# A change to a kernel

A Trainium2 kernel in raw Bass. Each change is traced through the code before it is run; then its result is given, and at the end why.

## The inputs

From the reference program:

~~~python
D_MODEL = 1024
BATCH = 1
SEQ = 512
DEPTH = 2
GRID_W = 64
CTX_LEN = 256
EPS = 1e-6
POOL_WINDOWS = (2, 4, 8, 16)
POOL_GROUPS = len(POOL_WINDOWS)
POOL_GROUP_DIM = D_MODEL // 8
POOL_WIDTH = POOL_GROUPS * POOL_GROUP_DIM
SGU_HEADS = 4
SGU_HEAD_DIM = D_MODEL // 8
SGU_WIDTH = SGU_HEADS * SGU_HEAD_DIM
CHUNK = 128
AB_IN = 2 * POOL_WIDTH + 3 * SGU_WIDTH
AB_MIX = POOL_WIDTH + SGU_WIDTH
FNET_HEADS = 4
FNET_HEAD_DIM = D_MODEL // 8
FNET_WIDTH = FNET_HEADS * FNET_HEAD_DIM
MLA_HEADS = 8
QK_NOPE = 64
QK_ROPE = 32
V_DIM = 64
Q_LORA = D_MODEL // 4
KV_LORA = D_MODEL // 8
MLA_WIDTH = MLA_HEADS * V_DIM
CD_IN = 2 * FNET_WIDTH + Q_LORA + KV_LORA + QK_ROPE + MLA_WIDTH
CD_MIX = FNET_WIDTH + MLA_WIDTH
ROPE_AXIS = QK_ROPE // 2
ROPE_BASE = 10000.0
Q_BLOCK = 128
ALPHA = (2 * DEPTH) ** 0.25
BETA = (8 * DEPTH) ** -0.25
N_EVEN = (DEPTH + 1) // 2
N_ODD = DEPTH // 2
CHUNK_2 = 64
HEAD_DIM = 64
N_HEADS_TOTAL = D_MODEL // HEAD_DIM
N_HEADS_B = N_HEADS_TOTAL // 4
def setup_inputs(seed=0):
    out = dict(first_inputs(seed))
    for name, value in second_inputs(seed + 1).items():
        if name != "x":
            out[name + "_2"] = value
    return out
def setup_inputs(seed=0):
    import zlib
    import numpy as np
    out = dict(_drawn_inputs(seed))
    spreads = {}
    factors = {'ctx': 8.0,
     'c_ctx': 5.279,
     'ab_b_mod': 8.0,
     'ab_pool_scale': 8.0,
     'ab_sgu_b': 8.0,
     'cd_b_mod': 8.0,
     'cd_q_norm': 8.0,
     'cd_kv_norm': 8.0,
     'cd_w_q_up': 6.632,
     'diff_lambda_k1_2': 8.0,
     'rel_bias_2': 2.681}
    for name, (base, spread) in spreads.items():
        noise = np.random.default_rng([zlib.crc32(name.encode()), seed]).standard_normal(out[name].shape)
        drawn = base * np.exp(spread * noise) if base else spread * noise
        out[name] = __import__('jax').numpy.asarray(drawn.astype(out[name].dtype))
    for name, factor in factors.items():
        out[name] = (out[name] * factor).astype(out[name].dtype)
    return out
~~~

## The kernel

This version passes the check below. Parts that the changes do not touch are left out, as marked.

~~~python
from contextlib import ExitStack
import math
import numpy as np
import concourse.bass as bass
from concourse import mybir
F32 = mybir.dt.float32
F32R = mybir.dt.float32r
ACT = mybir.ActivationFunctionType
ALU = mybir.AluOpType
AX = mybir.AxisListType
P = 128
D = 1024
KT = D // P
L = 512
LC = 256
LA = L + LC
NT = L // P
NC = LC // P
# ... lines 19 to 23 left out
HALO = 8
# ... lines 25 to 29 left out
NEG = -1e30
CAP = 44.0
CW = 256
RANGES = ((0, L), (L, LC))
HALVES = ((0, L // 2), (L // 2, L // 2))
PAD_OFF = (HALO, 2 * HALO + L)
# ... lines 36 to 42 left out
LATENTS, LATENT_Q, LATENT_N = 1024, 256, 416
# ... lines 44 to 49 left out
LATE_MOD = [("ab_w_mod", c0) for c0 in range(2 * D, 3 * D, CW)] + [("cd_w_mod", c0) for c0 in range(0, 3 * D, CW)]
TAIL = 4
FAST_FROM = 2
FAST_ORDER = ((1, "A11", "a"), (6, "S2", "b"), (5, "S1", "c"), (7, "S3", "b"), (2, "A12", "a"), (3, "S4", "c"), (4, "A22", "b"))
FAST_PLACE = {"A11": 0, "A12": 1, "A22": 2, "S1": 3, "S2": 4, "S3": 5, "S4": 6}
STARTS = {0: 0, 1: 512, 3: 896, 2: 1024}
ROWS = {t: STARTS[NT - 1 - t] for t in range(NT)}
# ... lines 57 to 70 stand in the diff
    else:
        AB_STEPS.append(("split", (2, 3, 4, 5, 8, 9)[_i]))
# ... lines 73 to 80 stand in the diff
AB_MID = [(kind, g, r) for kind in ("pool", "sgu") for r in range(2) for g in range(4)]
AB_TAIL = [("norm", "ab_x", 0), ("norm", "ab_x", 1), ("turn", "ab_x", 0), ("norm", "ab_x", 2), ("turn", "ab_x", 1), ("norm", "ab_x", 3),
           ("turn", "ab_x", 2), ("turn", "ab_x", 3), ("norm", "ab_c", 0), ("norm", "ab_c", 1)]
class Signal:
    def __init__(self, sem, step=1):
        self.sem, self.step, self.count, self.values = sem, step, 0, {}
    def mark(self, event):
        self.count += self.step
        self.values[event] = self.count
        return self.sem, self.step
    def __getitem__(self, event):
        return self.sem, self.values.get(event, 1)
    def top(self):
        return self.sem, max(1, self.count, *self.values.values(), 1)
# ... lines 95 to 99 left out
class Ring:
    def __init__(self, slots):
        self.slots, self.at = list(slots), 0
    def take(self):
        self.at += 1
        return self.slots[(self.at - 1) % len(self.slots)]
    def take_pair(self):
        if self.at % 2:
            self.take()
        b = self.take()
        self.take()
        return b
# ... lines 112 to 116 left out
    for ch in (6, 0, 7, 1, 2, 3, 4, 5, 8, 9):
# ... lines 118 to 120 left out
    for ch, columns in enumerate(CD_CHUNKS):
# ... lines 122 to 142 left out
def mix_streams():
# ... lines 144 to 149 left out
    for letter, both in (("a", "band_pair"), ("d", "diff_quad")):
        single = streams[letter]
        streams[letter] = [step for i in range(0, len(single), 2) for step in [(both, *single[i][1:]), *single[i:i + 2]]]
    for letter, both, items in (("c", "band_value_pair", bands), ("g", "diff_value_pair", diffs)):
# ... lines 154 to 171 left out
    for letter, name, n in (("m", "assemble_norm", NT), ("l", "assemble_gain", NT), ("y", "out_end", NT), ("q", "square", NT - 1), ("r", "turn", NT - 1)):
# ... lines 173 to 193 left out
    at = {letter: iter([step for step in steps if engine in MIX_ENGINES[step[0]].split()]) for letter, steps in mix_streams().items()}
    order = [next(at[letter]) for letter in MIX_LETTERS[engine]]
    assert all(next(rest, None) is None for rest in at.values())
# ... lines 197 to 202 left out
def build(nc, A, out):
    ctx = ExitStack()
    names = [0]
    def sb(scope, name, shape, dt=F32):
        names[0] += 1
        return scope.enter_context(nc.sbuf_tensor(f"{name}_{names[0]}", shape, dt))
    with ctx:
        signals = []
        def signal(name, step=1):
            signals.append(Signal(ctx.enter_context(nc.semaphore(name)), step))
# ... lines 213 to 218 stand in the diff
        pool_w_landed, sgu_w_landed, sgu_b_landed = (signal(f"{n}_landed", 16) for n in ("pool_w", "sgu_w", "sgu_b"))
        pre_g_landed = signal("pre_g_landed", 16)
        count_landed, post_g_landed = signal("inv_count_landed", 16), signal("post_g_landed", 16)
        g_row_landed, b_row_landed = signal("g_row_landed", 16), signal("b_row_landed", 16)
# ... lines 223 to 226 left out
        psum_full = signal("psum_full")
        w_hi_made, silu_c_made, mod_row_made = signal("w_hi_made"), signal("silu_c_made"), signal("mod_row_made")
        scaled_act, h_hi_made, ab_kept = signal("scaled_by_act"), signal("h_hi_made"), signal("ab_kept")
# ... lines 230 to 240 left out
        scale_made, part_made, h_lo_made = signal("one_plus_scale_made"), signal("scaled_by_dve"), signal("h_lo_made")
# ... lines 242 to 254 left out
        bank_of, freed = {}, {}
        psum = ctx.enter_context(nc.psum_tensor("psum", [P, 8 * BANK], F32))
        def bank(b, n=BANK, off=0):
            return psum[:, b * BANK + off:b * BANK + off + n]
        def full(event, n=BANK, off=0):
            return bank(bank_of.get(event, 0), n, off)
        def rows(event, p0, p1, n=BANK, off=0):
# ... lines 262 to 276 left out
        main_hi = sb(ctx, "h_hi", [P, KT, L], F32R)
        main_lo = sb(ctx, "h_lo", [P, KT, L], F32R)
# ... lines 279 to 288 left out
        ctx_hi, ctx_lo = sb(ctx_parts, "ctx_hi", [P, KT, LC], F32R), sb(ctx_parts, "ctx_lo", [P, KT, LC], F32R)
# ... lines 290 to 299 left out
        mod_ab = sb(first, "mod", [P, 24, 2])
        mod_cd = sb(first, "mod_odd", [P, 24, 2])
        scale1 = sb(first, "one_plus_scale", [P, KT, 2])
# ... lines 303 to 305 left out
        ctx_scope, ab = ExitStack(), ExitStack()
        CTX = sb(ctx_scope, "CTX", [P, NC, D])
        x_turned = X[:, :, :].rearrange("p q (j n) -> p (q j) n", j=2)
        ctx_turned = CTX[:, :, :].rearrange("p q (j n) -> p (q j) n", j=4)
# ... lines 310 to 312 left out
        pooled_in = sb(ab, "pool_in", [P, 4, HALO * 3 + LA])
# ... lines 314 to 324 left out
        late_w = [t[:, 0:3, :].rearrange("p a b -> p (a b)")[:, 0:KT * CW].rearrange("p (k n) -> p k n", n=CW) for t in (u_gated, silu_ga)]
# ... lines 326 to 395 left out
        turned = {"a": [work[0], work[1]], "b": [work[2], pre_g[:, L:D]]}
# ... lines 397 to 409 left out
        values = {0: ((v_a, 0, 0, 256),), 1: ((v_a, 256, 0, P), (v_c, 0, P, P)), 2: ((v_c, P, 0, 256),), 3: ((v_b, 0, 0, 256),)}
# ... lines 411 to 414 left out
        def tokens(h, k, off, n):
            return h[0][:, k, off:off + n] if off < L else h[1][:, k, off - L:off - L + n]
        h_hi, h_lo = (main_hi, ctx_hi), (main_lo, ctx_lo)
# ... lines 418 to 456 left out
        def weights(key):
            nk, n = shape_of(CHUNK[key])
            return [t[:, 0:nk * n].rearrange("p (k n) -> p k n", k=nk) for t in split_tiles(key)]
# ... lines 460 to 480 left out
        def rows_of(hd):
            return slice(32 * ROPE_AT[hd % 4], 32 * ROPE_AT[hd % 4] + 32)
        def v_place(ch, t):
            return CW * (t % 2) if ch == 6 else 0
        def mod_turn_of(n):
# ... lines 486 to 492 stand in the diff
        work_order += [("ct", c, h) for c in range(NC) for h in range(2)]
        work_order += [("latents", t) for t in range(6)]
        work_order += [("rope", "kr"), ("rope", 0), ("rope", 1)] + [("fnet", g) for g in range(4)]
        work_order += [("attn", t) for t in range(NT)] + [("lnw", "cd", t, h) for t in range(NT) for h in range(2)]
        work_number = {event: i for i, event in enumerate(work_order)}
        def work_tile(event):
            return work[work_number[event] % 3]
        def work_free(event):
            i = work_number[event] - 3
            if i < 0:
                return consts_set["half"]
            was = work_order[i]
            if was[0] == "gb":
                return u_gated_made[was]
            if was[0] == "lnw":
                return residual[was]
            if was[0] == "latents":
                return psum_full["kvt", was[1]]
            if was[0] == "rope":
                return rope_step[was]
            return h_lo_made[was]
# ... lines 514 to 518 left out
        def sync_program(sp):
            loaded = [0]
            def raws_to(end):
                while loaded[0] < min(end + 1, len(PLAN)):
# ... lines 523 to 525 left out
                    if kind == "rows":
                        src = A[name][layer][c0:c0 + 2 * P, :]
                    elif kind == "latents":
                        src = A[name][layer][c0:c0 + L, LATENTS:LATENTS + LATENT_N]
                    elif kind == "pieces":
                        src = A[name][layer][:, c0[-1][0]:c0[-1][0] + c0[-1][1]]
                    elif name == "ab_w_in":
                        src = None
                    else:
                        src = A[name][layer][:, c0:c0 + n]
# ... lines 536 to 546 left out
                    src = A["l_ab_w_in"][c0 // CW].rearrange("p (k n) -> p k n", k=KT) if src is None else src.rearrange("(k p) n -> p k n", p=P)
                    sp.dma_start(dst, src).then_inc(*raw_landed[c % 2].mark(c))
                    loaded[0] += 1
            def mod_chunk(w, c0):
                return A["l_" + w][c0 // CW].rearrange("p (k n) -> p k n", k=KT)
            sp.dma_start(cols[:, :], A["l_columns"]).then_inc(*cols_landed.mark("all"))
            sp.dma_start(ident[:, :], A["k_ident"]).then_inc(*ident_landed.mark("all"))
            for p in range(4):
                for n in (p, p + 4):
                    sp.dma_start(mod_w[n][:, :, :], mod_chunk("ab_w_mod", n * CW)).then_inc(*mod_landed[n].mark(n))
# ... lines 557 to 570 stand in the diff
                before = m - 1 if m > 12 else m - 3
                sp.wait_ge(*psum_full["modp", 8 + before if m > 2 else 7])
                w, c0 = LATE_MOD[m]
                sp.dma_start(late_w[s], mod_chunk(w, c0)).then_inc(*late_landed[s].mark(m))
# ... lines 575 to 606 left out
            sp.wait_ge(*h_lo_made["sgu", 3, 1])
            sp.dma_start(ab_g[:, :], A["ab_ln_g"][0].partition_broadcast(P)).then_inc(*g_row_landed.mark("ab"))
            sp.dma_start(ab_b[:, :], A["ab_ln_b"][0].partition_broadcast(P)).then_inc(*b_row_landed.mark("ab"))
# ... lines 610 to 631 left out
            sp.wait_ge(*h_lo_made["attn", NT - 1])
# ... lines 633 to 646 left out
            for layer in range(DEPTH):
                for s in (("ffn", 1, layer), ("mix", layer), ("ffn", 2, layer)):
# ... lines 649 to 653 left out
                    if s[0] == "mix":
# ... lines 655 to 666 left out
                        sp.wait_ge(*weighed["sum", s, 4 * NT - 1])
# ... lines 668 to 677 left out
        def tensor_program(pe):
            holder = {}
            rot = Ring(range(8))
            def claim(b, event):
                if b in holder:
                    pe.wait_ge(*freed.get(holder[b], (psum_full.sem, 1)))
                holder[b] = event
                bank_of[event] = b
                return b
            def done(m, event):
                m.then_inc(*psum_full.mark(event))
            def mm(o, lhsT, rhs, start, stop):
                return pe.matmul(o, lhsT, rhs, start=start, stop=stop, skip_group_check=True)
            def mm3(o, st_hi, st_lo, mv_hi, mv_lo, start, stop):
                mm(o, st_hi, mv_hi, start, False)
                mm(o, st_hi, mv_lo, False, False)
                return mm(o, st_lo, mv_hi, False, stop)
# ... lines 695 to 697 left out
            def end(key):
                psum_full.values["used", key] = psum_full.count
# ... lines 700 to 711 left out
            def mod_product(n, w, b=None):
                event = ("modp", n)
                b = claim(rot.take() if b is None else b, event)
                for k in range(KT):
                    p0 = 32 * (k % 4)
                    m = mm(psum[p0:p0 + 32, b * BANK:b * BANK + CW], silu_c[:, k, :], w[:, k, :], k < 4, k > KT - 5)
                done(m, event)
            def mod_turn(n, b=None):
                event = ("modt", n)
                b = claim(rot.take() if b is None else b, event)
                pe.wait_ge(*mod_row_made[n])
                for j in range(2):
                    m = pe.transpose(bank(b, P, P * j), mod_row[mod_turn_of(n) % 2][:, j * P:(j + 1) * P], ident[:, :])
                done(m, event)
            def turn(kind, t, src, banks=None):
                for h in range(2):
                    b = claim(banks[h] if banks else rot.take(), (kind, t, h))
                    for k in range(4):
                        m = pe.transpose(bank(b, P, k * P), src[:, (4 * h + k) * P:(4 * h + k + 1) * P], ident[:, :])
                    done(m, (kind, t, h))
            def gate_row(event, mod, h, s):
                b = claim(rot.take(), event)
                pe.wait_ge(*mod_made[11 if mod is mod_ab else 23])
# ... lines 735 to 791 left out
            def keep_busy(n):
                for _ in range(n):
                    mm(bank(7, P), ones[:, :], ones[:, :], True, True)
            def first_mods(p):
# ... lines 796 to 800 left out
                for n in (p, p + 4):
                    mod_turn(n, 4 + n // 4)
            def values_part(p):
                if p < 2:
                    pe.wait_ge(*w_lo_made[("ab_in", 6), "first"] if p == 0 else w_lo_made["ab_in", 6])
                w = weights(("ab_in", 6))
                for k in (2 * p, 2 * p + 1):
                    pe.wait_ge(*h_lo_made["xs", p, k % 2])
                    for t in range(NT):
                        if k == t % 2 == 0:
                            claim(t // 2, ("v", 6, t + 1))
# ... lines 812 to 817 stand in the diff
                w = weights(("ab_in", 0))
                for j in range(2):
                    event = ("ab", 0, j, 0)
                    if p == 0:
                        claim(2 + j, event)
                    for k in (2 * p, 2 * p + 1):
                        m = mm3(full(event), w[0][:, k, j * P:(j + 1) * P], w[1][:, k, j * P:(j + 1) * P], main_hi[:, k, :], main_lo[:, k, :],
                                k == 0, k == KT - 1)
                    if p == 3:
                        done(m, event)
            pe.wait_ge(*ident_landed["all"])
# ... lines 829 to 885 stand in the diff
                    end(("ab_in", step[1]))
                    if step[1] == 7:
                        ring = rot
            mid = Ring([4, 5, 6, 7])
            def pool_group(g, r):
                off, n = RANGES[r]
                b = claim(mid.take(), ("pool", g, r))
                done(mm(bank(b, n), pool_w[:, g, :], pooled_in[:, g, PAD_OFF[r]:PAD_OFF[r] + n], True, True), ("pool", g, r))
# ... lines 894 to 899 left out
            def ab_ready(k):
                pe.wait_ge(*h_lo_made[("pool", k, 0) if k < 4 else ("sgu", k - 4, 0)])
# ... lines 902 to 951 left out
            pe.wait_ge(*h_lo_made["sgu", 3, 1])
# ... lines 953 to 988 left out
            pe.wait_ge(*h_lo_made["xo", NT - 1, 1])
            for ch in range(8):
                w = begin(("cd_in", ch))
                if ch == 4:
                    pe.wait_ge(*h_lo_made["ct", NC - 1, 1])
# ... lines 994 to 1195 left out
            def mixing(layer, before):
# ... lines 1197 to 1218 left out
                for step in MIX_ORDER["pe"]:
# ... lines 1220 to 1304 left out
                    elif kind == "stick_turn":
# ... lines 1306 to 1308 left out
                        pe.wait_ge(*stick_step["weights", s, h])
# ... lines 1310 to 1313 left out
                    elif kind == "stick_value_pair":
# ... lines 1315 to 1317 left out
                        pe.wait_ge(*stick_step["turned", s, h, 2])
                        pe.wait_ge(*stick_step["turned", s, h + 1, 2])
# ... lines 1320 to 1361 left out
        def scalar_program(act):
            def spare_free(key):
                s = key[0]
                if s == "ab_out":
                    act.wait_ge(*h_lo_made["pool", 3, 1])
# ... lines 1367 to 1369 left out
                elif s[0] == "mix":
                    act.wait_ge(*h_lo_made["stick", s, 2])
                else:
                    act.wait_ge(*psum_full["chunk", s, 2 * (slot_of[key] - 2) + 1])
            def split_hi(key):
# ... lines 1375 to 1381 left out
                act.activation(split_tiles(key)[0][:, 0:nk * n], raw[c % 2][:, 0:nk * n], ACT.Copy).then_inc(*w_hi_made.mark(key))
# ... lines 1383 to 1385 left out
            def split_first(key, rest):
                c, at = CHUNK[key], slice(2 * CW, KT * CW) if rest else slice(0, 2 * CW)
                act.wait_ge(*raw_landed[c % 2][c])
                act.activation(split_tiles(key)[0][:, at], raw[c % 2][:, at], ACT.Copy).then_inc(*w_hi_made.mark(key if rest else (key, "first")))
            def split_piece(c, i):
# ... lines 1391 to 1395 left out
                act.activation(split_tiles(key)[0][:, at], raw[CHUNK[key] % 2][:, at], ACT.Copy).then_inc(*w_hi_made.mark((key, i)))
            def copy(o, event, src, kept, name=None, func=ACT.Copy, **kw):
                act.wait_ge(*psum_full[event])
                act.activation(o, src, func, **kw).then_inc(*kept.mark(name or event))
                freed[event] = kept[name or event]
# ... lines 1401 to 1405 left out
            def mod_copy(n):
                i = mod_turn_of(n)
                if i > 1:
                    act.wait_ge(*psum_full["modt", i - 2 if i > 9 else MOD_FIRST[i - 2]])
                event = ("modp", n)
                copy(mod_row[i % 2][:, :], event, full(event, CW), mod_row_made, n)
            def turn(kind, t, hi, off, scale, shift):
# ... lines 1413 to 1426 stand in the diff
                wv = work_tile(event)[:, :].rearrange("p (k n) -> p k n", k=4)
                act.wait_ge(*part_made["sum", event])
                act.activation(tokens(hi, slice(4, 8), off, P), wv, ACT.Copy).then_inc(*h_hi_made.mark(event))
            def split_hi_of(event, o, src, ready):
                act.wait_ge(*ready)
                act.activation(o, src, ACT.Copy).then_inc(*h_hi_made.mark(event))
            def gate_copy(event, s, h):
                copy(gate_rows[:, s, h * BANK:(h + 1) * BANK], event, full(event), gate_row_made)
            def normalize(s, t, tile):
                act.wait_ge(*residual["ln_bias", s, t])
                i = {"ab_x": 0, "ab_c": 4, "cd": 6}[s] + t
                act.activation(tile, tile, ACT.Identity, scale=stat("ln", i, 14, 15), bias=stat("ln", i, 15, 16)).then_inc(*normed.mark((s, t)))
            def turn_square(s, t):
# ... lines 1440 to 1442 left out
                act.activation(wide[1][:, :], X[:, t, :], ACT.Square, scale=D ** -0.5,
                               accum_out=stat("turn", t, 0, 1)).then_inc(*squared.mark(("turn", s, t)))
            def turn_hi(s, t):
                for h in range(2):
                    event = ("rt", s, t, h)
                    act.wait_ge(*psum_full[event])
                    act.activation(main_hi[:, 4 * h:4 * h + 4, t * P:(t + 1) * P], full(event).rearrange("p (k n) -> p k n", k=4),
                                   ACT.Copy).then_inc(*h_hi_made.mark(event))
# ... lines 1451 to 1493 left out
            def features(p):
                event, k = ("xs", p, 0), 2 * p
                w = work_tile(event)
                act.wait_ge(*work_free(event))
                act.wait_ge(*scale_made["ab", p])
                act.wait_ge(*x_landed[p]["turned"])
                act.activation(w[:, :], x_turned[:, k, :], ACT.Identity, scale=scale1[:, k, 0:1], bias=mod_ab[:, k, 0:1]).then_inc(*scaled_act.mark(event))
                act.wait_ge(*scaled_act[event])
                act.activation(main_hi[:, k, :], w[:, :], ACT.Copy).then_inc(*h_hi_made.mark(event))
# ... lines 1503 to 1508 stand in the diff
                if p == 0:
                    split_first(("ab_in", 6), False)
                features(p)
                if p == 0:
# ... lines 1513 to 1531 stand in the diff
                    _, ch, j, r = step
                    off, n = RANGES[r]
                    g, event = 2 * (ch % 2) + j, ("ab", ch, j, r)
# ... lines 1535 to 1541 stand in the diff
                        copy(u_gated[:, g, off:off + n], event, full(event, n), ab_kept)
                    else:
                        act.wait_ge(*work_free(("gb", ch, j, r)))
                        copy(work_tile(("gb", ch, j, r))[:, 0:n], event, full(event, n), gb_silu, func=ACT.Silu)
            for event in AB_MID:
# ... lines 1547 to 1550 left out
                split_hi_of(event, tokens(h_hi, g + 4 * (kind == "sgu"), off, n), work_tile(event)[:, 0:n], part_made[event])
# ... lines 1552 to 1564 left out
            for ch in range(8):
# ... lines 1566 to 1569 left out
                if ch == 5:
                    for t in range(6):
                        w = work_tile(("latents", t))
                        act.wait_ge(*work_free(("latents", t)))
# ... lines 1574 to 1603 left out
            for hd in range(4):
# ... lines 1605 to 1608 left out
                if hd == 1:
                    act.wait_ge(*rope_step["rope", "kr"])
                    for i in range(4):
                        at = rows_of(i)
                        act.activation(kT[i][at, :], krT[at, :], ACT.Copy).then_inc(*keys_shared.mark(i))
# ... lines 1614 to 1682 left out
            def ffn(f, layer, before, more):
# ... lines 1684 to 1694 left out
                def hi_blocks(key, name):
                    if name == "A1":
# ... lines 1697 to 1699 left out
                        src = raw[CHUNK[key] % 2][:, :].rearrange("p (k n) -> p k n", k=KT)[:, :, 0:P]
                    else:
                        dst, src = fast_weights(key, "A22")[0], fast_block(key, 1, 1)
                    act.activation(dst, src, ACT.Copy).then_inc(*w_hi_made.mark((key, name)))
                def hi_mixed(key, name):
                    act.wait_ge(*(fast_first if name in ("S1", "S2") else fast_mixed)[key, name])
                    dst, _, src = fast_weights(key, name)
# ... lines 1707 to 1764 left out
            def mixing(layer, before):
                s = ("mix", layer)
                def put(c0, half_, off, n):
                    dst, scale = feature[c0]
# ... lines 1769 to 1777 left out
                for step in MIX_ORDER["act"]:
# ... lines 1779 to 1805 left out
                    elif kind == "diff_scores":
                        _, i, h, t = step
                        for mp in range(2):
                            w = (map1 if mp else map0)[i % 2][:, 0:(t + 1) * P]
                            act.wait_ge(*maxed["b", s, i, mp])
                            act.activation(w, w, ACT.Exp, bias=stat("diff", i, mp, mp + 1), scale=-1.0, accum_out=stat("diff", i, 2 + mp, 3 + mp)).then_inc(
# ... lines 1812 to 1818 left out
                    elif kind == "stick_log":
# ... lines 1820 to 1826 left out
                        act.activation(soft[:, :], soft[:, :], ACT.Ln, bias=1.0).then_inc(*stick_step.mark(("log", s, h)))
                    elif kind == "stick_exp":
# ... lines 1829 to 1831 left out
                        act.activation(z[:, :], z[:, :], ACT.Exp).then_inc(*stick_step.mark(("weights", s, h)))
# ... lines 1833 to 1841 left out
                    elif kind == "stick_split":
                        i = step[1]
                        act.wait_ge(*stick_step["values", s, 2 * i])
                        act.wait_ge(*stick_step["values", s, 2 * i + 1])
                        if i == 0:
                            act.wait_ge(*psum_full["used", ("mix_in", layer, len(MIX_CHUNKS) - 1)])
                        act.activation(main_hi[:, 5 + i, :], q_c[:, i, :], ACT.Copy).then_inc(*h_hi_made.mark(("stick", s, i)))
# ... lines 1849 to 1874 left out
        def vector_program(dve):
# ... lines 1876 to 1903 left out
            def split_lo_of(event, o, src, hi):
                dve.wait_ge(*h_hi_made[event])
                dve.tensor_tensor(o, src, hi.bitcast(F32), ALU.subtract).then_inc(*h_lo_made.mark(event))
            def bias_variance(event, a, scale, weight=1.0):
                dve.tensor_scalar(a, a, scale / weight ** 2, EPS / weight ** 2, ALU.mult, ALU.add).then_inc(*biased.mark(event))
            dve.memset(silu_c[:, :, :], 0.0).then_inc(*silu_zeroed.mark("all"))
            def mod_turn(n):
                dst, name, ch = mods(n)
                event = ("modt", n)
                if n == 0:
                    dve.wait_ge(*cols_landed["all"])
                dve.wait_ge(*psum_full[event])
                out_ = dst[:, 2 * ch:2 * ch + 2, :]
                for j in range(2):
                    m = dve.tensor_reduce(dst[:, 2 * ch + j, :], full(event, P, P * j).rearrange("p (g c) -> p c g", g=4)[:, 0:2, :], AX.X, ALU.add)
                m.then_inc(*mod_made.mark(("sum", n)))
                freed[event] = mod_made["sum", n]
                dve.wait_ge(*mod_made["sum", n])
                dve.tensor_tensor(out_, out_, col(name, 2 * ch, 2).unsqueeze(2).broadcast_to([P, 2, 2]), ALU.add).then_inc(*mod_made.mark(n))
            def turn(kind, t, hi, lo, off, scale, shift):
# ... lines 1924 to 1936 stand in the diff
                    ks = slice(4 * h, 4 * h + 4)
                    split_lo_of(event, tokens(lo, ks, off, P), work_tile(event)[:, :].rearrange("p (k n) -> p k n", k=4), tokens(hi, ks, off, P))
            def layer_norm(s, t, tile, grow, g_row):
                event, y = ("y", s, t), psum[:, y_bank(s, t) * BANK:(y_bank(s, t) + 2) * BANK]
                if s == "cd":
                    dve.wait_ge(*ln_made["ab_x", t])
                else:
                    dve.wait_ge(*(x_landed[t] if s == "ab_x" else ctx_landed)["all"])
# ... lines 1945 to 1950 left out
                for h in range(2):
                    w, sl = work_tile(("lnw", s, t, h)), slice(h * BANK, (h + 1) * BANK)
                    dve.wait_ge(*work_free(("lnw", s, t, h)))
# ... lines 1954 to 1984 left out
            def turn_scale(s, t):
                if t == 0:
                    dve.wait_ge(*pre_g_landed[s])
                dve.wait_ge(*rsqrt_made["turn", s, t])
                dve.scalar_tensor_tensor(out=wide[1][:, :], in0=X[:, t, :], scalar=stat("turn", t, 2, 3), in1=pre_g[:, :], op0=ALU.mult,
                                         op1=ALU.mult).then_inc(*residual.mark(("scaled", s, t)))
# ... lines 1991 to 2049 left out
            def features(p):
# ... lines 2051 to 2053 left out
                dve.tensor_scalar(scale1[:, 2 * p:2 * p + 2, :], mod_ab[:, 8 + 2 * p:10 + 2 * p, :], 1.0, None, ALU.add).then_inc(*scale_made.mark(("ab", p)))
                event, k = ("xs", p, 1), 2 * p + 1
                w = work_tile(event)
                dve.wait_ge(*work_free(event))
                dve.wait_ge(*x_landed[p]["turned"])
                dve.wait_ge(*scale_made["ab", p])
                dve.tensor_scalar(w[:, :], x_turned[:, k, :], scale1[:, k, 0:1], mod_ab[:, k, 0:1], ALU.mult, ALU.add).then_inc(*part_made.mark(("sum", event)))
                if p == 0:
                    split_first(("ab_in", 6), False)
                dve.wait_ge(*part_made["sum", event])
                for j in range(2):
                    split_lo_of(("xs", p, j), main_lo[:, 2 * p + j, :], work_tile(("xs", p, j))[:, :], main_hi[:, 2 * p + j, :])
                if p == 0:
# ... lines 2067 to 2075 stand in the diff
                dve.wait_ge(*psum_full["v", 7, t])
                for i, ps in zip(heads, places):
                    m = dve.bn_stats(stat("v", i, 0, 6), ps)
                m.then_inc(*v_stats.mark((t, 0)))
                dve.wait_ge(*v_stats[t, 0])
                for i in heads:
                    m = dve.bn_aggr(stat("v", i, 6, 8), stat("v", i, 0, 6))
                m.then_inc(*v_stats.mark((t, 1)))
                dve.wait_ge(*v_stats[t, 1])
                bias_variance(("v", t), v_stat(t, 7), 1.0)
                dve.wait_ge(*rsqrt_made["v", t])
                for hd, i, ps in zip(range(4), heads, places):
# ... lines 2088 to 2114 stand in the diff
                        dve.tensor_tensor(u_gated[:, g, off:off + n], u_gated[:, g, off:off + n], work_tile(event)[:, 0:n],
                                          ALU.mult).then_inc(*u_gated_made.mark(event))
            def mid_product(event):
                kind, g, r = event
                off, n = RANGES[r]
                w = work_tile(event)[:, 0:n]
                dve.wait_ge(*work_free(event))
                dve.wait_ge(*psum_full[event])
                if kind == "pool":
                    dve.scalar_tensor_tensor(out=w, in0=full(event, n), scalar=col("ab_pool_scale", g), in1=silu_ga[:, g, off:off + n],
                                             op0=ALU.mult, op1=ALU.mult).then_inc(*part_made.mark(event))
                    freed[event] = part_made[event]
                    return
                dve.tensor_tensor(w.rearrange("p (q i) -> p q i", i=P), full(event, n).rearrange("p (q i) -> p q i", i=P),
                                  sgu_b[:, g, :].unsqueeze(1).broadcast_to([P, n // P, P]), ALU.add).then_inc(*part_made.mark(("biased", event)))
                freed[event] = part_made["biased", event]
                dve.wait_ge(*part_made["biased", event])
                dve.tensor_tensor(w, w, u_gated[:, g, off:off + n], ALU.mult).then_inc(*part_made.mark(event))
# ... lines 2133 to 2198 left out
            def fold_tokens(hd):
                near, away = f_in[:, hd, 0:2 * P], f_in[:, hd, 2 * P:]
                dve.wait_ge(*cd_kept["cd", hd // 2, hd % 2])
                dve.tensor_tensor(f_fh[:, hd, :], near, away, ALU.subtract)
                dve.tensor_tensor(near, near, away, ALU.add).then_inc(*f_folded.mark(("near", hd)))
                dve.wait_ge(*f_folded["near", hd])
                dve.tensor_tensor(away[:, 0:P], near[:, 0:P], near[:, P:], ALU.add)
                dve.tensor_tensor(away[:, P:], near[:, 0:P], near[:, P:], ALU.subtract).then_inc(*f_folded.mark(hd))
            def x_rows(t):
                if t == 0:
                    dve.wait_ge(*g_row_landed["ab"])
                    dve.wait_ge(*b_row_landed["ab"])
# ... lines 2211 to 2349 left out
            def ffn(f, layer, before, more):
# ... lines 2351 to 2377 left out
                def lo_blocks(key, name):
                    dve.wait_ge(*w_hi_made[key, name])
                    if name == "A1":
                        dst, hi = [w_split[slot_of[key]][j][:, 0:2 * L].rearrange("p (k n) -> p k n", k=KT) for j in (1, 0)]
                        src = raw[CHUNK[key] % 2][:, :].rearrange("p (k n) -> p k n", k=KT)[:, :, 0:P]
                    else:
                        hi, dst, _ = fast_weights(key, "A22")
                        src = fast_block(key, 1, 1)
# ... lines 2386 to 2440 left out
                        dve.tensor_tensor(rest, rest, wide[q % 2][:, quarter:], ALU.mult).then_inc(*fast_summed.mark((s, q, "end")))
# ... lines 2442 to 2484 left out
            def mixing(layer, before):
# ... lines 2486 to 2500 left out
                for step in MIX_ORDER["dve"]:
# ... lines 2502 to 2510 left out
                    elif kind == "band_scores":
                        _, i, h, t = step
                        width, near = (t + 1) * P, min((t + 1) * P, 256)
# ... lines 2514 to 2528 left out
                        dve.tensor_tensor_reduce(out=w[:, width - near:width], in0=full(event, near, width - near), in1=band_bias[:, h, 256 - near:256],
                                                 scale=1.0, scalar=lowest if width > near else -NEG, op0=ALU.add, op1=ALU.min,
# ... lines 2531 to 2635 left out
                        dve.tensor_tensor(ov, ov, sub_g[:, :].unsqueeze(1).broadcast_to([P, 4, 64]), ALU.mult).then_inc(*ob_step.mark(("done", s, t)))
# ... lines 2637 to 2652 left out
        def gpsimd_program(pool):
# ... lines 2654 to 2663 left out
            for g, window in enumerate(POOL_WINDOWS):
# ... lines 2665 to 2668 left out
                src, width, span, side = pooled_in[:, g, :], LA + 3 * HALO, 1, 0
                while span < window:
                    width -= span
                    dst = sums[:, side, :]
                    pool.tensor_tensor(dst[:, 0:width], src[:, 0:width], src[:, span:span + width], ALU.add).then_inc(*pooled.mark(("sum", g, span)))
                    pool.wait_ge(*pooled["sum", g, span])
                    src, side, span = dst, 1 - side, 2 * span
# ... lines 2676 to 2730 left out
                        pool.tensor_scalar(band_bias[:, :, :], band_bias[:, :, :], -1.0, 0.0, ALU.mult, ALU.add).then_inc(*masked.mark((s, "bias")))
# ... lines 2732 to 2795 left out
def kernel(**inputs):
# ... lines 2797 to 2812 left out
    A = {n: nc.dram_tensor(f"in_{n}", a.shape, mybir.dt.from_np(a.dtype), kind="ExternalInput").ap()
# ... lines 2814 to 2818 left out
~~~

## The check

Each version is built for the chip and then run in the instruction-level simulator with its race detector on. The run must end, and the outputs must be finite and agree with the reference within bounds. A version can fail by a data race, a semaphore race, a deadlock, NaN or inf, wrong values, a read of memory that it has not written, or a refusal by the build. The simulator fills memory that was never written with NaN and refuses most reads of bytes that still belong to an earlier tile. The race detector takes semaphore waits and drains, with what follows from them, as order. Queue order serves between TensorE's matmuls and transposes, except in the row-tile case below; on another engine it does not order a compute instruction's write after an earlier compute instruction's read, whatever the distance. It also counts as data races, when nothing orders them, two engines on one PSUM bank and 32-partition quadrant, reads included; two matmuls from different row tiles of one tiling mode into one bank and quadrant; and two Pool instructions in which different Q7 cores both read or both write the same 16 partitions, the cores being counted from each operand's start partition. A wait on an engine's compute instruction covers its earlier compute instructions. Most reads of SBUF or PSUM bytes last written under another tensor's name are refused, padding included.

## Change 1, to the kernel above

~~~diff
--- before.py
+++ after.py
@@ -57,14 +57,11 @@
 SW = 1280
 LAST = ("ffn", 2, DEPTH - 1)
 MOD_FIRST = (0, 4, 1, 5, 2, 6, 3, 7)
-AB_STEPS = [("turn", 5), ("made", 0, 0, 0), ("made", 0, 1, 0), ("v", 6, 4), ("v", 6, 5), ("end", 6), ("split", 7),
-            ("group", 0, 0, 1), ("group", 0, 1, 1), ("end", 0), ("split", 1), ("mod", 8, 9)]
+AB_STEPS = [("split", 7), ("made", 0, 0, 0), ("made", 0, 1, 0), ("made", 0, 0, 1), ("made", 0, 1, 1), ("mod", 8), ("end", 0), ("split", 1)]
 for _t in range(6):
-    AB_STEPS += [("v", 7, _t), ("vn", _t)]
-    if _t % 2:
-        AB_STEPS.append(("mod", 9 + _t, 10 + _t))
+    AB_STEPS += [("v", 7, _t), ("vn", _t), ("mod", 9 + _t)]
 AB_STEPS.append(("end", 7))
-MOD_BEHIND = {(1, 0, 0): (16, 17), (1, 1, 0): (18, 19), (2, 0, 0): (20,), (2, 1, 0): (21,), (3, 0, 0): (22,), (3, 1, 0): (23,)}
+MOD_BEHIND = {(1, 0, 0): (15, 16), (1, 0, 1): (17,), (1, 1, 0): (18, 19), (2, 0, 0): (20,), (2, 1, 0): (21,), (3, 0, 0): (22,), (3, 1, 0): (23,)}
 for _i, _ch in enumerate((1, 2, 3, 4, 5, 8, 9)):
     if _ch == 9:
         AB_STEPS.append(("split_out",))
@@ -73,8 +70,7 @@
     for _j in range(2):
         for _r in range(2):
             AB_STEPS.append(("group", _ch, _j, _r))
-            if (_ch, _j, _r) in MOD_BEHIND:
-                AB_STEPS.append(("mod", *MOD_BEHIND[_ch, _j, _r]))
+            AB_STEPS += [("mod", n) for n in MOD_BEHIND.get((_ch, _j, _r), ())]
             if _ch in (4, 5) and _r == 0:
                 AB_STEPS.append(("gate", _ch - 4, _j))
     AB_STEPS.append(("end", _ch))
@@ -213,6 +209,7 @@
             return signals[-1]
         cols_landed, ident_landed = signal("columns_landed", 16), signal("ident_landed", 16)
         x_landed, ctx_landed = [signal(f"x_landed_{i}", 16) for i in range(NT)], signal("ctx_landed", 16)
+        ctx_part_landed = [signal(f"ctx_part_landed_{i}", 16) for i in range(4)]
         raw_landed = [signal(f"raw_landed_{i}", 16) for i in range(2)]
         mod_landed = [signal(f"mod_w_landed_{i}", 16) for i in range(8)]
         late_landed = [signal(f"late_mod_landed_{i}", 16) for i in range(3)]
@@ -486,7 +483,7 @@
             return MOD_FIRST.index(n) if n < 8 else n
         def mods(n):
             return (mod_ab, "ab_b_mod", n) if n < 12 else (mod_cd, "cd_b_mod", n - 12)
-        work_order = [("xs", p, j) for p in range(4) for j in range(2)] + [("xt", t, h) for t in range(NT, NT + NC) for h in range(2)]
+        work_order = [event for p in range(4) for event in (("xs", p, 0), ("xs", p, 1), ("xc", p))]
         work_order += [("gb", ch, j, r) for ch in (8, 9) for j in range(2) for r in range(2)] + AB_MID
         for step, *which in AB_TAIL:
             work_order += [(("lnw", *which) if step == "norm" else ("xo", which[1])) + (h,) for h in range(2)]
@@ -557,14 +554,15 @@
                 sp.dma_start(X[:, p, :], A["l_x_turned"][p]).then_inc(*x_landed[p].mark("turned"))
                 if p == 0:
                     raws_to(1)
-            sp.dma_start(CTX[:, :, :], A["l_ctx_turned"]).then_inc(*ctx_landed.mark("turned"))
+                at = slice(2 * p * LC, (2 * p + 2) * LC)
+                sp.dma_start(CTX[:, :, :].rearrange("p q n -> p (q n)")[:, at], A["l_ctx_turned"].rearrange("p q n -> p (q n)")[:, at]).then_inc(
+                    *ctx_part_landed[p].mark(p))
             def plain_tokens():
                 sp.wait_ge(*scaled_act["xs", 3, 0])
                 sp.wait_ge(*part_made["sum", ("xs", 3, 1)])
                 for t in range(NT):
                     sp.dma_start(X[:, t, :], A["x"][0, t * P:(t + 1) * P, :]).then_inc(*x_landed[t].mark("all"))
-                sp.wait_ge(*scaled_act["xt", NT + 1, 0])
-                sp.wait_ge(*part_made["sum", ("xt", NT + 1, 1)])
+                sp.wait_ge(*scaled_act["xc", 3])
                 sp.dma_start(CTX[:, :, :], A["ctx"][0].rearrange("(t p) d -> p t d", p=P)).then_inc(*ctx_landed.mark("all"))
             def late(m):
                 s = m % 3 if m < 12 else 0
@@ -812,6 +810,32 @@
                             bank_of["v", 6, t] = t // 2
                         mm3(full(("v", 6, t), CW, v_place(6, t)), tokens(h_hi, k, t * P, P), tokens(h_lo, k, t * P, P), w[0][:, k, :],
                             w[1][:, k, :], k == t % 2 == 0, k == KT - 1)
+            def ctx_values_part(p):
+                w = weights(("ab_in", 6))
+                pe.wait_ge(*h_lo_made["xc", p])
+                if p == 0:
+                    claim(6, ("v", 6, 5))
+                    bank_of["v", 6, 4] = 6
+                for k in (2 * p, 2 * p + 1):
+                    for t in (4, 5):
+                        m = mm3(full(("v", 6, t), CW, v_place(6, t)), tokens(h_hi, k, t * P, P), tokens(h_lo, k, t * P, P), w[0][:, k, :],
+                                w[1][:, k, :], k == t % 2 == 0, k == KT - 1)
+                if p == 3:
+                    done(m, ("v", 6, 5))
+                    end(("ab_in", 6))
+            def ctx_group_part(p):
+                w = weights(("ab_in", 0))
+                if p == 0:
+                    claim(7, ("ab", 0, 1, 1))
+                    bank_of["ab", 0, 0, 1] = 7
+                for j in range(2):
+                    event = ("ab", 0, j, 1)
+                    for k in (2 * p, 2 * p + 1):
+                        m = mm3(full(event, LC, j * LC), w[0][:, k, j * P:(j + 1) * P], w[1][:, k, j * P:(j + 1) * P], ctx_hi[:, k, :], ctx_lo[:, k, :],
+                                k == j == 0, k == KT - 1)
+                if p == 3:
+                    done(m, event)
+                    psum_full.values["ab", 0, 0, 1] = psum_full.count
             def group_part(p):
                 if p < 2:
                     pe.wait_ge(*w_lo_made[("ab_in", 0), "first"] if p == 0 else w_lo_made["ab_in", 0])
@@ -829,57 +853,55 @@
             pe.wait_ge(*silu_c_made["c_ctx"])
             pe.wait_ge(*consts_set["ones"])
             keep_busy(15)
+            def pair_parts(p):
+                values_part(p)
+                if p < 3:
+                    group_part(p)
+                ctx_values_part(p)
+                if p == 3:
+                    group_part(p)
+                ctx_group_part(p)
             first_mods(0)
             keep_busy(12)
-            values_part(0)
-            group_part(0)
+            pair_parts(0)
             first_mods(1)
-            keep_busy(6)
             first_mods(2)
-            values_part(1)
-            group_part(1)
+            pair_parts(1)
             first_mods(3)
-            values_part(2)
-            group_part(2)
-            values_part(3)
-            group_part(3)
+            pair_parts(2)
+            pair_parts(3)
             rot.at = 0
-            near = Ring((6, 7, 4, 2, 3))
+            near = Ring((5, 4, 2, 3, 7))
             open_turn = []
-            def close_turns(ring):
-                while open_turn:
-                    mod_turn(open_turn.pop(0), ring.take())
-            def late_products(numbers, ring):
-                for n in numbers:
-                    m = n - 8
-                    s = m % 3 if m < 12 else 0
-                    pe.wait_ge(*late_landed[s][m])
-                    mod_product(n, late_w[s], ring.take())
-                close_turns(ring)
-                open_turn.extend(numbers)
+            def close_turn(ring):
+                if open_turn:
+                    mod_turn(open_turn.pop(), ring.take())
+            def late_product(n, w, ring):
+                mod_product(n, w, ring.take())
+                close_turn(ring)
+                open_turn.append(n)
             ring = near
             for step in AB_STEPS:
                 kind = step[0]
                 if kind == "v":
                     _, ch, t = step
                     w = begin(("ab_in", ch)) if t == 0 else weights(("ab_in", ch))
-                    if ch == 6:
-                        pe.wait_ge(*h_lo_made["xt", t, 1])
-                    if t % 2 == 0 or ch == 7:
-                        b = claim(5 if ch == 6 else near.take(), ("v", ch, t + 1 if ch == 6 else t))
-                    bank_of["v", ch, t] = b
+                    b = claim(near.take(), ("v", ch, t))
                     for k in range(KT):
                         m = mm3(bank(b, CW, v_place(ch, t)), tokens(h_hi, k, t * P, P), tokens(h_lo, k, t * P, P), w[0][:, k, :], w[1][:, k, :],
                                 k == 0 and v_place(ch, t) == 0, k == KT - 1)
                     done(m, ("v", ch, t))
                 elif kind == "mod":
-                    late_products(step[1:], ring)
+                    m = step[1] - 8
+                    s = m % 3 if m < 12 else 0
+                    pe.wait_ge(*late_landed[s][m])
+                    late_product(8 + m, late_w[s], ring)
                 elif kind == "group":
                     _, ch, j, r = step
                     w = begin(("ab_in", ch)) if j == r == 0 else weights(("ab_in", ch))
                     project(("ab", ch, j, r), w, j * P, P, h_hi, h_lo, *RANGES[r], ring)
                     if (ch, j, r) == (3, 1, 1):
-                        close_turns(rot)
+                        close_turn(rot)
                 elif kind == "gate":
                     gate_row(step, mod_ab, step[2], step[1])
                 elif kind == "end":
@@ -1413,14 +1435,13 @@
                 event = (kind, t, 0)
                 wv = work_tile(event)[:, :].rearrange("p (k n) -> p k n", k=4)
                 act.wait_ge(*work_free(event))
-                act.wait_ge(*(ctx_landed["turned"] if kind == "xt" else psum_full[event]))
-                src = ctx_turned[:, 0:4, (t - NT) * P:(t - NT + 1) * P] if kind == "xt" else full(event).rearrange("p (k n) -> p k n", k=4)
+                act.wait_ge(*psum_full[event])
+                src = full(event).rearrange("p (k n) -> p k n", k=4)
                 for k in range(4):
                     m = act.activation(wv[:, k, :], src[:, k, :], ACT.Identity, scale=scale[:, k:k + 1], bias=shift[:, k:k + 1])
                     if k == 3:
                         m.then_inc(*scaled_act.mark(event))
-                if kind != "xt":
-                    freed[event] = scaled_act[event]
+                freed[event] = scaled_act[event]
                 act.wait_ge(*scaled_act[event])
                 act.activation(tokens(hi, slice(0, 4), off, P), wv, ACT.Copy).then_inc(*h_hi_made.mark(event))
                 event = (kind, t, 1)
@@ -1503,6 +1524,17 @@
                 event = ("xs", p, 1)
                 act.wait_ge(*part_made["sum", event])
                 act.activation(main_hi[:, k + 1, :], work_tile(event)[:, :], ACT.Copy).then_inc(*h_hi_made.mark(event))
+            def ctx_features(p):
+                event = ("xc", p)
+                w = work_tile(event)[:, :].rearrange("p (k n) -> p k n", k=2)
+                act.wait_ge(*work_free(event))
+                act.wait_ge(*ctx_part_landed[p][p])
+                for i in range(2):
+                    k = 2 * p + i
+                    m = act.activation(w[:, i, :], ctx_turned[:, k, :], ACT.Identity, scale=scale1[:, k, 1:2], bias=mod_ab[:, k, 1:2])
+                m.then_inc(*scaled_act.mark(event))
+                act.wait_ge(*scaled_act[event])
+                act.activation(ctx_hi[:, 2 * p:2 * p + 2, :], w, ACT.Copy).then_inc(*h_hi_made.mark(event))
             for p in range(4):
                 mod_copy(p)
                 mod_copy(p + 4)
@@ -1513,19 +1545,15 @@
                     split_first(("ab_in", 0), False)
                     split_first(("ab_in", 6), True)
                     split_first(("ab_in", 0), True)
-            turn("xt", 4, h_hi, L, scale1[:, :, 1], mod_ab[:, 0:8, 1])
+                ctx_features(p)
             for step in AB_STEPS:
                 kind = step[0]
-                if kind == "turn":
-                    t = step[1]
-                    turn("xt", t, h_hi, t * P, scale1[:, :, 1], mod_ab[:, 0:8, 1])
-                elif kind == "split":
+                if kind == "split":
                     split_at(CHUNK["ab_in", step[1]])
                 elif kind == "split_out":
                     split_at(CHUNK["ab_out", 0])
                 elif kind == "mod":
-                    for n in step[1:]:
-                        mod_copy(n)
+                    mod_copy(step[1])
                 elif kind == "gate":
                     gate_copy(step, step[1], step[2])
                 elif kind in ("group", "made"):
@@ -1535,7 +1563,7 @@
                     if ch < 2:
                         if ch == j == r == 0:
                             act.wait_ge(*zeroed["all"])
-                        copy(pooled_in[:, g, PAD_OFF[r]:PAD_OFF[r] + n], event, full(event, n), ab_kept)
+                        copy(pooled_in[:, g, PAD_OFF[r]:PAD_OFF[r] + n], event, full(event, n, j * LC if ch == 0 and r else 0), ab_kept)
                     elif ch < 4:
                         copy(silu_ga[:, g, off:off + n], event, full(event, n), ab_kept, func=ACT.Silu)
                     elif ch < 6:
@@ -1924,13 +1952,12 @@
                 event = (kind, t, 1)
                 wv = work_tile(event)[:, :].rearrange("p (k n) -> p k n", k=4)
                 dve.wait_ge(*work_free(event))
-                dve.wait_ge(*(ctx_landed["turned"] if kind == "xt" else psum_full[event]))
-                src = ctx_turned[:, 4:8, (t - NT) * P:(t - NT + 1) * P] if kind == "xt" else full(event).rearrange("p (k n) -> p k n", k=4)
+                dve.wait_ge(*psum_full[event])
+                src = full(event).rearrange("p (k n) -> p k n", k=4)
                 for k in range(4):
                     m = dve.tensor_scalar(wv[:, k, :], src[:, k, :], scale[:, 4 + k:5 + k], shift[:, 4 + k:5 + k], ALU.mult, ALU.add)
                 m.then_inc(*part_made.mark(("sum", event)))
-                if kind != "xt":
-                    freed[event] = part_made["sum", event]
+                freed[event] = part_made["sum", event]
                 dve.wait_ge(*part_made["sum", event])
                 for h in range(2):
                     event = (kind, t, h)
@@ -2067,9 +2094,10 @@
                     split_first(("ab_in", 0), False)
                     split_first(("ab_in", 6), True)
                     split_first(("ab_in", 0), True)
+                event = ("xc", p)
+                split_lo_of(event, ctx_lo[:, 2 * p:2 * p + 2, :], work_tile(event)[:, :].rearrange("p (k n) -> p k n", k=2), ctx_hi[:, 2 * p:2 * p + 2, :])
             for p in range(4):
                 features(p)
-            turn("xt", 4, h_hi, h_lo, L, scale1[:, :, 1], mod_ab[:, 0:8, 1])
             def v_norms(t):
                 heads = [4 * t + hd for hd in range(4)]
                 places = [full(("v", 6 + hd // 2, t), P, hd % 2 * P + v_place(6 + hd // 2, t)) for hd in range(4)]
@@ -2088,27 +2116,24 @@
                     m = dve.tensor_scalar(v_norm[:, t, hd * P:(hd + 1) * P], ps, stat("v", i, 6, 7), stat("v", i, 8, 9), ALU.subtract, ALU.mult)
                 m.then_inc(*v_normed.mark(t))
                 freed["v", 6, t] = freed["v", 7, t] = v_normed[t]
-            last_mods = []
+            last_mod = [None]
             for step in AB_STEPS:
                 kind = step[0]
-                if kind == "turn":
-                    t = step[1]
-                    turn("xt", t, h_hi, h_lo, L + (t - NT) * P, scale1[:, :, 1], mod_ab[:, 0:8, 1])
-                elif kind == "vn":
+                if kind == "vn":
                     v_norms(step[1])
                 elif kind == "split":
                     split_at(CHUNK["ab_in", step[1]])
                 elif kind == "split_out":
                     split_at(CHUNK["ab_out", 0])
                 elif kind == "mod":
-                    for n in last_mods:
-                        mod_turn(n)
-                    last_mods[:] = step[1:]
+                    if last_mod[0]:
+                        mod_turn(last_mod[0])
+                    last_mod[0] = step[1]
                 elif kind == "group":
                     _, ch, j, r = step
                     off, n = RANGES[r]
                     if (ch, j, r) == (3, 1, 1):
-                        mod_turn(last_mods[0])
+                        mod_turn(last_mod[0])
                     if ch > 7:
                         event, g = ("gb", ch, j, r), 2 * (ch % 2) + j
                         dve.wait_ge(*gb_silu["ab", ch, j, r])
~~~

### Trace

1. Hunks in order.
- `AB_STEPS` and `MOD_BEHIND`: one mod per step; `("made",0,j,1)` replaces the context groups; `("end",6)` and the `v 6` steps leave the list.
- New semaphores `ctx_part_landed[0..3]`.
- `work_order`: `xs p 0`, `xs p 1`, `xc p` per p.
- SP: `CTX` is loaded in four parts; the reload waits on `scaled_act["xc",3]`.
- PE: `ctx_values_part` (bank 6), `ctx_group_part` (bank 7), `pair_parts`, ring `near = (5,4,2,3,7)`, one turn at a time.
- ACT: `ctx_features`; `turn` loses `xt`; the `made` copy gets offset `j*LC`.
- DVE: `split_lo_of` for `xc`; `last_mod`.

2. Work tiles. There are 12 entries before and after, so later numbers stay. `xs p 0` always uses `work[0]`, `xs p 1` uses `work[1]`, `xc p` uses `work[2]`. `work_free(("xc",p))` is `h_lo_made["xc",p-1]`, marked after DVE's read, which waited on `h_hi_made`, ACT's last read. The view `k=2` gives 2×256, matching `ctx_turned[:, k, :]` (1024/4 = 256). `scale1` was waited for in ACT's `features(p)` through `scale_made["ab",p]`. `gb` entries 12 to 14 wait on entries 9 to 11, all `h_lo_made`. No cycle: DVE marks `xc p-1` before it needs anything of trip p.

3. `CTX`. Part p covers flat columns 512p to 512p+512, which is k = 2p, 2p+1; p = 3 ends at 2048 = NC·D. Each part has its own semaphore. ACT is now the only printed reader of the turned copy, and `scaled_act["xc",3]` covers its earlier reads. The reload cannot overtake them.

4. Banks 6 and 7 in the first phase. `mod_turn(n, 4 + n // 4)` uses banks 4 and 5; `values_part` 0 and 1; `group_part` 2 and 3. The banks of `mod_product` in `first_mods` (lines 796 to 800) are left out. Can they be derived? In the passing order `first_mods(1)` runs while banks 0 to 3 hold open groups, opened at p = 0 and closed at p = 3. Two candidates remain for products p and p+4: banks 6 and 7, or banks 4 and 5 shared with the turns. `rot.take()` from 0 would hit the open banks 0 to 3 in the passing code, so it is excluded unless `rot.at` is set in unseen lines.

5. The case of products in 6 and 7. `first_mods(1)` would call `claim(6, ...)` with holder `("v",6,5)`, wait for `freed["v",6,5] = v_normed[5]`, which needs `psum_full["v",7,5]`, issued later on PE: a deadlock. The case of 4 and 5: `claim(4, modp p)` waits on the previous turn's `freed`; `claim(4, modt p)` waits on `freed["modp",p] = mod_row_made[p]`, the same event `mod_turn` waits for. That is consistent. The printed evidence: the old code took bank 5 for `v 6 4/5` and began `near` at 6, 7; the new `near` begins 5, 4. Neither decides it. SP's `psum_full["modp", 7]` names no bank. The printed lines do not show a conflict; the question stays open on unseen lines.

6. `keep_busy(12)` writes bank 7 with start set, before `pair_parts(0)`. The `keep_busy(6)` after `first_mods(1)` is removed; it would have cleared the open group in bank 7. If products lived in bank 7, `keep_busy(12)` after `first_mods(0)` would write bank 7 unordered against ACT's `mod_copy` read of `("modp",4)`, a bank race in the passing code, unless the wait `mod_row_made[4]` in `mod_turn(4)` covers it. It does cover it, so this too leaves step 5 open. The removed `keep_busy(6)` after `first_mods(1)` is covered likewise.

7. Accumulation flags. In `ctx_values_part`, `k == t % 2 == 0` is true only for k = 0, t = 4; t = 5 writes columns 256 to 511 with bits clear. In `ctx_group_part`, `k == j == 0` starts once; j = 1 at k = 0 overwrites columns 256 to 511. The Trainium skill, "PSUM — Partial Sum Buffer", states that one start flag per bank with disjoint columns works. `h_lo_made["xc",p]` is waited in `ctx_values_part` before both. Weights `("ab_in",0)` are waited in `group_part` at p = 0, 1, which precedes `ctx_group_part`.

8. Readers of banks 6 and 7. `psum_full["ab",0,0,1]` is set to the count of the last matmul, so ACT reads after the whole bank is done. The holder `("ab",0,1,1)` is freed by the second copy, covering the first. `v_norms(4)` waits `psum_full["v",7,4]`, later than all bank 6 writes. Bank 6 is outside `near`; under `rot` its claim waits `v_normed[5]`, which covers `v_norms(4)`.

9. `near` by hand: mod 8→5; v0→4; mod 9→2, turn 8→3; v1→7; mod 10→5, turn 9→4; v2→2; mod 11→3, turn 10→7; v3→5; mod 12→4, turn 11→2; v4→3; mod 13→7, turn 12→5; v5→4; mod 14→2, turn 13→3. First claims of 2, 3, 7 wait on the `made` copies, which ACT issues before `mod 8`. Turn 9 on bank 4 waits `v_normed[0]`; mod 11 on bank 3 waits DVE's turn 8, done at step mod 9. v4 on 3 waits ACT's copy 11. Every holder is at least a step older, and no reader depends on the claimer.

10. `mod_row`. `mod_copy(n)` waits `psum_full["modt", n-2]`. PE issues turn n-2 at step n-1, after product n-1, needing `mod_row_made[n-2]`. For n = 8, 9 the waits are `modt` 3 and 7. At the end, `close_turn(rot)` pops 23 and DVE turns `last_mod[0]` = 23. Mods 8 to 23 each appear once: 8, 9–14, 15–23.

11. `late_w`. Slot m % 3 waits product m−3; for m ≥ 12 slot 0 waits m−1 (m = 12 waits 9). Slots 0 and 1 alias `u_gated` and `silu_ga`. m = 10 (mod 18, slot 1) follows group (1,1,0) as before, ahead of chunk 2's writes to `silu_ga`; mods 19 to 23 keep their places. Does SP's order block? Product 9 is now needed before `v 7 1`, and product 17 earlier by a step. Where `late(m)` sits among `raws_to` (lines 575 to 606) is left out. Mods 9, 11, 13, 15 move later than before, and 10, 12, 14 stand after v1, v3, v5 as before; 16 and 17 stay or move later; none of these moves earlier past a chunk. A new cycle through SP is not shown.

12. Ends and splits. `("split",7)` comes first on ACT and DVE; `end(("ab_in",6))` is recorded in `ctx_values_part(3)`, after the last use of those weights and before group 0 finishes. `("end",0)` follows mod 8 on PE, and ACT's `split 1` follows its own `mod 8` copy; no cycle. `split 7` needs PE work of `pair_parts(3)`, which needs `ctx_features(3)`, issued earlier on ACT.

13. Weighing. No fault follows from the printed lines. The open risk is the bank of the first products; if 6 or 7, a deadlock at `first_mods(1)`. The riskiest new printed access is ACT's read of bank 7, closed by `psum_full.values["ab", 0, 0, 1] = psum_full.count`. The forecast is a pass, with moderate confidence.

Verdict before the run: it passes the check (chance of passing: 66 in 100).

### Result

The version passed the check. It also gave the right result on a Trainium2 chip.

## Why change 1 passed

A near version failed with a data race:

~~~text
PsumBankConflict: PSUM bank conflict (core 0): Activation READ(psum) and the earlier PE WRITE(psum) both use PSUM bank 7, partitions 0-31, and nothing orders them: the earlier instruction is PE instruction #351 and engine Activation is only synchronized with PE instructions through #345.
Prior Instruction I-1009 :  PE Matmult out=[dt.float32@psum_set+3840:[[4096, 128], [1, 256]]] in=[dt.float32r@ctx_hi_29_set+1792:[[2048, 128], [1, 256]], dt.float32r@w_lo_10_set+1920:[[2048, 128], [1, 128]]] start_tensor_calc=False stop_tensor_calc=True tile_size=(128, 128) tile_position=(0, 0)  update:S[psum_full]++1
[cut]
~~~

From that version to this one:

~~~diff
--- before.py
+++ after.py
@@ -834,6 +834,7 @@
                         m = mm3(full(event, LC, j * LC), w[0][:, k, j * P:(j + 1) * P], w[1][:, k, j * P:(j + 1) * P], ctx_hi[:, k, :], ctx_lo[:, k, :],
                                 k == j == 0, k == KT - 1)
-                    if p == 3:
-                        done(m, event)
+                if p == 3:
+                    done(m, event)
+                    psum_full.values["ab", 0, 0, 1] = psum_full.count
             def group_part(p):
                 if p < 2:
~~~

The weakest place is PSUM bank 7. `ctx_group_part` packs two groups into it: `("ab",0,0,1)` in columns 0 to 255 and `("ab",0,1,1)` in columns 256 to 511. ScalarE reads them in two `made` copies, each after `act.wait_ge(*psum_full[event])`.

The deciding rule comes from the check and from the Trainium skill, "PSUM — Partial Sum Buffer": two engines on one bank and quadrant collide even at different columns, so the guard goes by bank.

In the near version `done(m, event)` stood inside the `j` loop, so the `j = 0` event fired with six matmuls still to come (two `k`, three per `mm3`). The message matches: ScalarE is synchronized through PE #345, the write is #351. That write has offset 3840 = 7·512 + 256, 256 columns, operands `ctx_hi` and `w_lo`, and the stop flag: the last matmul of `j = 1`. The message is cut before the read, but #345 is the last matmul of `j = 0`, and the ScalarE read that waits on that mark is the `("made",0,0,1)` copy.

This version marks once after the loop, and `psum_full.values["ab", 0, 0, 1] = psum_full.count` gives the first copy the same value. Both reads wait for the bank's last write. The next `near` claim of bank 7 waits on the second copy, which covers the first.

The trace in hindsight. Step 8 decided it; the near version's race confirms its first sentence.

Step 11 is false in "product 17 earlier by a step": mod 17 moves from behind group (1,0,0) to behind group (1,0,1), which is later. Its other counts hold: 9 moves from before v0 to after v0, 11 from after v1 to after v2, 13 from after v3 to after v4, and 15 from after v5 to after group (1,0,0), while 10, 12, 14 and 16 keep their places.

Steps 4, 5, 6 and 11 rested on left-out lines. The pass settles that `first_mods` does not deadlock on banks 6 and 7 and that SP closes no cycle.

To carry over. When a change packs two accumulation groups into one PSUM bank and quadrant, check that the first read by another engine waits on the last matmul into that bank, not on the last matmul of its own columns, unless the later matmuls wait for that read.
